# A change to a kernel

A Trainium2 kernel in Tile for eight cores. Each change is traced through the code before it is run; then its result is given, and at the end why.

## The inputs

From the reference program:

~~~python
D_MODEL = 1024
BATCH = 1
SEQ = 1024
DEPTH = 1
CHUNK = 64
Q_BLOCK = 128
MEM_LEN = 256
POOL_WIDTH = D_MODEL
POOL_WINDOWS = (2, 4, 8, 16)
POOL_GROUPS = len(POOL_WINDOWS)
POOL_GROUP_DIM = POOL_WIDTH // POOL_GROUPS
DIFF_HEADS = 8
DIFF_HEAD_DIM = 64
DIFF_WIDTH = DIFF_HEADS * 2 * DIFF_HEAD_DIM
LAMBDA_INIT_BASE = 0.8
LAMBDA_INIT_AMP = 0.6
LAMBDA_INIT_RATE = 0.3
REL_BUCKETS = 32
REL_MAX_DIST = 128
CROSS_HEADS = 4
CROSS_HEAD_DIM = D_MODEL // CROSS_HEADS
D_FF = 4 * D_MODEL
IN_WIDTH = POOL_WIDTH + 3 * DIFF_WIDTH
EPS = 1e-6
NEG_INF = -1e30
kernel_name = "hybrid_pool_diffattn_gated_encoder"
_drawn_inputs = setup_float32
def setup_float32(seed: int = 0) -> dict:
    key = jax.random.key(0)
    ks = jax.random.split(key, 32)
    f32 = jnp.float32
    def nrm(k, shape, fan_in):
        return jax.random.normal(k, shape, f32) * (fan_in ** -0.5)
    def gain(k, shape):
        return 1.0 + 0.05 * jax.random.normal(k, shape, f32)
    L = DEPTH
    return {
        "x": jax.random.normal(ks[0], (BATCH, SEQ, D_MODEL), f32),
        "mem": jax.random.normal(ks[1], (BATCH, MEM_LEN, D_MODEL), f32),
        "norm_mix_g": gain(ks[2], (L, D_MODEL)),
        "w_in": nrm(ks[3], (L, D_MODEL, IN_WIDTH), D_MODEL),
        "w_pool_group": nrm(ks[4], (L, POOL_GROUPS, POOL_GROUP_DIM, POOL_GROUP_DIM), POOL_GROUP_DIM),
        "pool_scale": gain(ks[5], (L, POOL_WIDTH)),
        "w_a_proj": nrm(ks[6], (L, POOL_WIDTH, D_MODEL), POOL_WIDTH),
        "lambda_q1": 0.1 * jax.random.normal(ks[7], (L, DIFF_HEAD_DIM), f32),
        "lambda_k1": 0.1 * jax.random.normal(ks[8], (L, DIFF_HEAD_DIM), f32),
        "lambda_q2": 0.1 * jax.random.normal(ks[9], (L, DIFF_HEAD_DIM), f32),
        "lambda_k2": 0.1 * jax.random.normal(ks[10], (L, DIFF_HEAD_DIM), f32),
        "subln_g": gain(ks[11], (L, 2 * DIFF_HEAD_DIM)),
        "rel_bias": 0.1 * jax.random.normal(ks[12], (REL_BUCKETS, DIFF_HEADS), f32),
        "w_b_proj": nrm(ks[13], (L, DIFF_WIDTH, D_MODEL), DIFF_WIDTH),
        "w_gate": nrm(ks[14], (L, D_MODEL, 2 * D_MODEL), D_MODEL),
        "b_gate": 0.01 * jax.random.normal(ks[15], (L, 2 * D_MODEL), f32),
        "w_out": nrm(ks[16], (L, D_MODEL, D_MODEL), D_MODEL),
        "norm_cross_g": gain(ks[17], (L, D_MODEL)),
        "norm_mem_g": gain(ks[18], (L, D_MODEL)),
        "w_cq": nrm(ks[19], (L, D_MODEL, D_MODEL), D_MODEL),
        "w_ckv": nrm(ks[20], (L, D_MODEL, 2 * D_MODEL), D_MODEL),
        "w_co": nrm(ks[21], (L, D_MODEL, D_MODEL), D_MODEL),
        "norm_mlp_g": gain(ks[22], (L, D_MODEL)),
        "w_ff1": nrm(ks[23], (L, D_MODEL, D_FF), D_MODEL),
        "w_ff2": nrm(ks[24], (L, D_FF, D_MODEL), D_FF),
        "final_norm_g": gain(ks[25], (D_MODEL,)),
    }
def setup_float32(seed=0):
    import zlib
    import numpy as np
    out = dict(_drawn_inputs(seed))
    spreads = {}
    factors = {'lambda_k1': 200.0,
     'lambda_q2': 8.0,
     'lambda_k2': 8.0,
     'subln_g': 2.698,
     'b_gate': 8.0,
     'norm_cross_g': 8.0,
     'norm_mem_g': 8.0,
     'lambda_q1': 64.0,
     'norm_mlp_g': 6.488}
    for name, (base, spread) in spreads.items():
        noise = np.random.default_rng([zlib.crc32(name.encode()), seed]).standard_normal(out[name].shape)
        drawn = base * np.exp(spread * noise) if base else spread * noise
        out[name] = __import__('jax').numpy.asarray(drawn.astype(out[name].dtype))
    for name, factor in factors.items():
        out[name] = (out[name] * factor).astype(out[name].dtype)
    return out
def setup_inputs():
    return {k: jnp.asarray(v).astype(jnp.bfloat16) for k, v in setup_float32(0).items()}
~~~

## The kernel

This version passes the check below. Parts that the changes do not touch are left out, as marked.

~~~python
import numpy as np
import concourse.bass as bass
from concourse import mybir
from concourse.replica_groups import get_cc_xor_peer_info
AX = ("core_a", "core_b", "hbm")
BF = mybir.dt.bfloat16
F16 = mybir.dt.float16
F32 = mybir.dt.float32
AF = mybir.ActivationFunctionType
ALU = mybir.AluOpType
XAX = mybir.AxisListType.X
EPS = 1e-6
# ... lines 13 to 53 left out
def kernel(tc, ins, outs):
    nc = tc.nc
    out = outs[0]
    V, S, T, P, SP = nc.vector, nc.scalar, nc.tensor, nc.gpsimd, nc.sync
    groups = [list(range(8))]
# ... lines 59 to 61 left out
    pid = nc.partition_id()
    x = ins["x"]
    w_in = ins["w_in"]
    def bcast(ap2d, n, parts=128):
        return bass.AP(ap2d.tensor, ap2d.offset, [[0, parts], [1, n]])
    def act(o, i, f=AF.Copy, **k):
        return S.activation(o, i, f, **k)
    def powr(o, ms, eps):
        act(o, ms, AF.Ln, bias=eps)
        act(o, o, AF.Exp, scale=-0.5)
    from contextlib import ExitStack
    es = ExitStack()
    with es:
        es.enter_context(tc.manual_schedule(engines={mybir.EngineType.SP}))
        W = es.enter_context(tc.sbuf_pool(name="W", bufs=6))
        K = es.enter_context(tc.sbuf_pool(name="K", bufs=1))
        dram = es.enter_context(tc.tile_pool(name="dram", bufs=1, space=bass.MemoryType.DRAM))
        S.preload_act_table_set("natural_log_exp_and_others")
        ident = K.tile([128, 128], F16, name="ident")
        identb = K.tile([128, 128], BF, name="identb")
        onesb = K.tile([128, 128], BF, name="onesb")
        V.memset(onesb[:], 1.0)
        epsc = K.tile([128, 1], F32, name="epsc")
        V.memset(epsc[:], EPS)
        rows = K.tile([64, 128], BF, name="rows")
        gT = K.tile([128, 64], F32, name="gT")
        xoT = K.tile([128, 8, 128], BF, name="xoT")
        poolA = K.tile([128, 8, 128], F16, name="poolA")
        gateA = K.tile([128, 16, 128], F16, name="gateA")
        oA = K.tile([128, 8, 128], F16, name="oA")
        gfB = K.tile([128, 1024], BF, name="gfB")
        pg = K.tile([128, 8, 256], BF, name="pg")
        tT = K.tile([128, 8, 128], F16, name="tT")
        ya = K.tile([128, 8, 128], F16, name="ya")
        xT = W.tile([128, 2, 8, 4, 128], F16, name="xT", tag="W")
        wa = W.tile([128, 8, 1024], BF, name="wa", tag="W")
        wb = W.tile([128, 8, 1024], BF, name="wb", tag="W")
        wo = W.tile([128, 8, 1024], BF, name="wo", tag="W")
        Ga = W.tile([128, 8, 8, 128], F16, name="Ga", tag="W")
        Va = W.tile([128, 8, 1024], F16, name="Va", tag="W")
        psS = es.enter_context(tc.psum_pool(name="psS", bufs=1))
        def mmt(shape=(128, 512), dt=F32):
            return psS.tile(list(shape), dt, name="mm", tag="mm", bufs=2)
        def dense_T(w, rhs, h):
            pt = mmt((128, 4, 128))
            for j in range(4):
                c0 = (h * 4 + j) * 128
                for d in range(8):
                    T.matmul(pt[:, j, :], lhsT=w[:, d, c0:c0 + 128], rhs=rhs[:, d, :], start=(d == 0), stop=(d == 7))
            return pt
        def load_ff1(j):
            SP.dma_start(f1[j][:], ins["w_ff1"][0, :, j * 1024:(j + 1) * 1024].rearrange("(t p) c -> p t c", p=128))
        with tc.sbuf_pool(name="A", bufs=1) as A:
            wst = A.tile([128, 4, 8, 128], BF, name="wst")
            wg = A.tile([128, 8, 256], BF, name="wg")
            wc = A.tile([128, 8, 768], BF, name="wc")
            wco = A.tile([128, 2, 1024], BF, name="wco")
            wcqT = A.tile([128, 2, 1024], BF, name="wcqT")
            xo = A.tile([128, 1024], BF, name="xo")
            mem = A.tile([128, 1024], BF, name="mem")
            xoN = A.tile([128, 8, 128], F16, name="xoN", tag="t1")
            mnT = A.tile([128, 8, 128], F16, name="mnT", tag="t2")
            ckT = A.tile([128, 2, 128], F16, name="ckT")
            cvT = A.tile([128, 2, 128], F16, name="cvT")
            Gr = A.tile([128, 8, 128], F16, name="Gr")
            Vr = A.tile([128, 1024], F16, name="Vr")
            pm = A.tile([128, 384], F16, name="pm")
            Bm = A.tile([128, 256], BF, name="Bm")
            qT = A.tile([128, 1024], F16, name="qT")
            kT = A.tile([128, 1024], F16, name="kT")
            vu = A.tile([128, 8, 256], F16, name="vu")
            gateT = A.tile([128, 8, 2, 128], F16, name="gateT")
            oS = A.tile([128, 8, 128], F16, name="oS")
            oSS = A.tile([128, 8], F32, name="oSS")
            ccs = ExitStack()
            cc = ccs.enter_context(tc.collective(replica_groups=groups, sems=7,
                                  shared_outs=[xT[:], poolA[:], gateA[:], oA[:], Ga[:], Va[:]]))
            def wslice(c):
                return w_in[0, :, bass.ds(pid * 128 + ((1, 2, 3, 0)[c] * 1024), 128)].rearrange("(t p) c -> p t c", p=128)
            def row_load(eng, i, nm):
                eng.dma_start(rows[i * 8:(i + 1) * 8, :], ins[nm][0, :].rearrange("(t p) -> t p", p=128))
            relb = A.tile([32, 1], BF, name="relb")
            ohs = A.tile([32, 512], F16, name="ohs")
            SP.dma_start(xo[:], x[0])
            S.dma_start(relb[:], ins["rel_bias"][:, :])
            S.dma_start(ohs[:], oh_c[:, :])
            S.dma_start(ident[:], id_c[:, :])
            row_load(S, 0, "norm_mix_g")
            P.memset(Bm[0:64, 192:256], -1e30)
            row_load(P, 3, "norm_mem_g")
            row_load(P, 2, "norm_cross_g")
            P.dma_start(rows[40:42, :], ins["b_gate"][0, :].rearrange("(t p) -> t p", p=128))
            P.dma_start(rows[42:43, :], ins["subln_g"][0:1, :])
            row_load(P, 1, "pool_scale")
            row_load(P, 4, "norm_mlp_g")
# ... lines 157 to 162 stand in the diff
            rbB = A.tile([32, 128], BF, name="rbB")
            V.tensor_copy(rbB[:], relb[:, 0:1].to_broadcast([32, 128]))
            T.matmul(fp[:], lhsT=rbB[:], rhs=ohs[:], start=True, stop=True)
            Fs = A.tile([128, 512], BF, name="Fs")
            V.tensor_copy(Fs[:], fp[:])
            fd = dram.tile([128, 512], BF, name="fd")
            S.dma_start(fd[:], Fs[:])
            fda = fd[:]
            def tok_norm(src, dstT, gcol, jk, name, on_act, sent=None):
                ss = A.tile([128, 2], F32, name=name + "s")
                if on_act:
                    act(jk, src[:], AF.Square, scale=1.0 / 32, accum_out=ss[:, 0:1])
                else:
                    V.scalar_tensor_tensor(jk, src[:], 1.0 / 1024, src[:], ALU.mult, ALU.mult, accum_out=ss[:, 0:1])
                powr(ss[:, 1:2], ss[:, 0:1], epsc[:, 0:1])
                xn = A.tile([128, 1024], F16, name="xn", tag="xn", bufs=2)
                V.tensor_scalar(xn[:], src[:], ss[:, 1:2], None, ALU.mult)
                for h in range(2):
                    pt = mmt((128, 4, 128), F16)
                    for d in range(4):
                        T.transpose(pt[:, d, :], xn[:, (h * 4 + d) * 128:(h * 4 + d + 1) * 128], ident[:])
                    V.tensor_tensor(dstT[:, h * 4:(h + 1) * 4, :], pt[:], gT[:, gcol + h * 4:gcol + h * 4 + 4].unsqueeze(2).to_broadcast([128, 4, 128]), ALU.mult)
                    if sent is not None:
                        sent(h)
            V.tensor_copy(identb[:], ident[:])
            rp = psS.tile([128, 8], BF, name="rp", tag="po")
            T.transpose(rp[:], rows[0:8, :], identb[0:8, 0:8])
            V.tensor_copy(gT[:, 0:8], rp[:])
            xinc = []
            def x_send(h):
                xinc.append(cc.remote_dma_broadcast_einops(xT[:, h].rearrange("p r t f -> p r (t f)"),
                                                           xoN[:, h * 4:(h + 1) * 4, :].rearrange("p t f -> p (t f)"),
                                                           remote_sem=cc.sems[5 + h], repeat="R p f -> S p R f"))
            tok_norm(xo, xoN, 0, wcqT[:, 0, :], "x", False, x_send)
            with tc.issue_after(cc.last_trigger.ins):
                P.memset(wc[0:1, 0, 256:257], 0.0)
            SP.dma_start(wc[:, :, 256:512], ins["w_ckv"][0, :, bass.ds(hh * 256 + 1024, 256)].rearrange("(t p) c -> p t c", p=128))
            for c in (2, 3):
                SP.dma_start(wst[:, c], wslice(c))
            S.dma_start(Bm[0:64, 0:192], bass.AP(fda.tensor, fda.offset + 127, [[511, 64], [1, 192]]))
            S.dma_start(Bm[64:128, :], bass.AP(fda.tensor, fda.offset + 127 + 64 * 511, [[511, 64], [1, 256]]))
            SP.dma_start(wc[:, :, 512:768], ins["w_cq"][0].rearrange("(t p) c -> p t c", p=128))
            SP.dma_start(wco[:], ins["w_co"][0].rearrange("(t p) c -> p t c", p=128))
            SP.dma_start(wg[:], ins["w_gate"][0].rearrange("(t p) c -> p t c", p=128))
            SP.dma_start(pg[:], ins["w_pool_group"][0].rearrange("g (t p) c -> p (g t) c", p=128))
            for w_, nm in ((wa, "w_a_proj"), (wb, "w_b_proj"), (wo, "w_out")):
                SP.dma_start(w_[:], ins[nm][0].rearrange("(t p) c -> p t c", p=128))
            SP.dma_start(gfB[:], bcast(ins["final_norm_g"][:], 1024))
            f1 = [W.tile([128, 8, 1024], BF, name="f1_0", tag="W")]
            load_ff1(0)
            for h in range(2):
                cc.wait_inc(cc.sems[5 + h], xinc[h], acquire=[xT[:, h]])
            rp2 = psS.tile([128, 64], BF, name="rp2", tag="po")
            T.transpose(rp2[:, 0:43], rows[0:43, :], identb[0:43, 0:43])
            V.tensor_copy(gT[:, 8:43], rp2[:, 8:43])
            V.tensor_scalar(gT[:, 16:24], gT[:, 16:24], 1.0 / 16.0, None, ALU.mult)
# ... lines 219 to 227 stand in the diff
                    for d in range(8):
                        T.matmul(pc[:, e, :], lhsT=wc[:, d, half * 256 + e * 128:half * 256 + (e + 1) * 128], rhs=mnT[:, d, :], start=(d == 0), stop=(d == 7))
                act((ckT, cvT)[half][:], pc[:, 0:2, :])
            def wcq_fill():
                for e in range(2):
                    pt = mmt((128, 1024), BF)
                    for d in range(8):
                        T.transpose(pt[:, d * 128:(d + 1) * 128], wc[:, d, 512 + e * 128:512 + (e + 1) * 128], identb[:])
                    act(wcqT[:, e, :], pt[:])
            def G_fill():
                for h in range(2):
                    pgm = mmt((128, 4, 128))
                    for d in range(4):
                        for e in range(2):
                            dd = h * 4 + d
                            T.matmul(pgm[:, d, :], lhsT=wcqT[:, e, dd * 128:(dd + 1) * 128], rhs=ckT[:, e, :], start=(e == 0), stop=(e == 1))
                    V.tensor_tensor(Gr[:, h * 4:(h + 1) * 4, :], pgm[:], gT[:, 16 + h * 4:20 + h * 4].unsqueeze(2).to_broadcast([128, 4, 128]), ALU.mult)
            def V_fill():
                for n in range(2):
                    pvm = mmt()
                    for e in range(2):
                        T.matmul(pvm[:], lhsT=cvT[:, e, :], rhs=wco[:, e, n * 512:(n + 1) * 512], start=(e == 0), stop=(e == 1))
                    act(Vr[:, n * 512:(n + 1) * 512], pvm[:])
            def G_send():
                incs[2] = cc.remote_dma_broadcast_einops(Ga[:].rearrange("p r t f -> p r (t f)"), Gr[:].rearrange("p t f -> p (t f)"),
                                                     remote_sem=cc.sems[2], repeat="R p f -> S p R f")
            def V_send():
                incs[3] = cc.remote_dma_broadcast_einops(Va[:], Vr[:], remote_sem=cc.sems[3], repeat="R p f -> S p R f")
            ckv_fill(0)
            def xo_fill():
                for h in range(2):
                    pt = mmt((128, 4, 128), BF)
                    for d in range(4):
                        T.transpose(pt[:, d, :], xo[:, (h * 4 + d) * 128:(h * 4 + d + 1) * 128], identb[:])
                    act(xoT[:, h * 4:(h + 1) * 4, :], pt[:])
            for hf in (1, 0):
                for c in range(2):
                    pq = mmt()
                    for d in range(8):
                        T.matmul(pq[:].rearrange("p (a b) -> p a b", a=4), lhsT=wst[:, c, d, :], rhs=xT[:, d // 4, hf * 4:(hf + 1) * 4, d % 4, :], start=(d == 0), stop=(d == 7))
                    if c == 0:
                        act(qT[:, hf * 512:(hf + 1) * 512], pq[:], scale=0.125)
                    else:
                        V.tensor_copy(kT[:, hf * 512:(hf + 1) * 512], pq[:])
            ls = A.tile([128, 8], F32, name="ls")
            lj = A.tile([128, 64], F32, name="lj")
            for i in range(2):
                V.tensor_tensor(lj[:], lv[:, 2 * i, :], lv[:, 2 * i + 1, :], ALU.mult)
                V.tensor_reduce(ls[:, i:i + 1], lj[:], XAX, ALU.add)
            act(ls[:, 2:4], ls[:, 0:2], AF.Exp)
            V.tensor_tensor(ls[:, 4:5], ls[:, 2:3], ls[:, 3:4], ALU.subtract)
            V.tensor_scalar(ls[:, 4:5], ls[:, 4:5], 0.2, None, ALU.add)
            V.scalar_tensor_tensor(ls[:, 5:6], ls[:, 4:5], -1.0, ls[:, 4:5], ALU.mult, ALU.max)
            V.tensor_scalar(ls[:, 5:6], ls[:, 5:6], 1.0, None, ALU.max)
            kap = A.tile([128, 4], F32, name="kap")
            V.reciprocal(kap[:, 0:1], ls[:, 5:6])
            V.scalar_tensor_tensor(kap[:, 1:2], ls[:, 4:5], -1.0, kap[:, 0:1], ALU.mult, ALU.mult)
            V.scalar_tensor_tensor(kap[:, 2:3], kap[:, 0:1], EPS, kap[:, 0:1], ALU.mult, ALU.mult)
            def vu_fill(t):
                pv = mmt((128, 2, 256))
                for j in range(2):
                    for d in range(8):
                        T.matmul(pv[:, j, :].rearrange("p (a c) -> p a c", a=2), lhsT=xT[:, d // 4, t + j, d % 4, :], rhs=wst[:, 2:4, d, :],
                                 start=(d == 0), stop=(d == 7))
                (act if t % 4 == 0 else V.tensor_copy)(vu[:, t:t + 2, :], pv[:])
            def pool_fill():
                for h in range(2):
                    pp = mmt((128, 4, 128))
                    for j in range(4):
                        i = h * 4 + j
                        T.matmul(pp[:, j, :], lhsT=vu[:, i, 128:256], rhs=pm[:, 128:256] if i == 0 else pm[:, 0:128], start=True, stop=(i == 0))
                        if i:
                            T.matmul(pp[:, j, :], lhsT=vu[:, i - 1, 128:256], rhs=pm[:, 256:384], start=False, stop=True)
                    act(poolT[:, h * 4:(h + 1) * 4, :], pp[:])
                incs[0] = cc.remote_dma_broadcast_einops(poolA[:], poolT[:], remote_sem=cc.sems[0], rearrange="R p S f -> S p R f")
            def gate_fill(j, hf):
                pgt = mmt()
                for d in range(8):
                    T.matmul(pgt[:].rearrange("p (a b) -> p a b", a=4), lhsT=wg[:, d, j * 128:(j + 1) * 128], rhs=xT[:, d // 4, hf * 4:(hf + 1) * 4, d % 4, :], start=(d == 0), stop=(d == 7))
                th = A.tile([128, 512], F32, name="th", bufs=2)
                V.tensor_scalar(th[:], pgt[:], gT[:, 40 + j:41 + j], -80.0, ALU.add, ALU.max)
                act(th[:], th[:], AF.Exp, scale=-1.0)
                act(th[:], th[:], AF.Ln, bias=1.0)
                act(gateT[:, hf * 4:(hf + 1) * 4, j, :], th[:].rearrange("p (a b) -> p a b", a=4), AF.Exp, scale=-1.0)
            def gate_send():
                incs[1] = cc.remote_dma_broadcast_einops(
                    gateA[:].rearrange("p (r j) f -> p r (j f)", j=2), gateT[:].rearrange("p s j f -> p s (j f)"),
                    remote_sem=cc.sems[1], rearrange="R p S f -> S p R f")
            st = {}
            incs = {}
            def arrive(i, t):
                cc.wait_inc(cc.sems[i], incs[i], acquire=[t[:]])
            poolT = A.tile([128, 8, 128], F16, name="poolT", tag="xn", bufs=2)
            oT = A.tile([128, 8, 128], F16, name="oT", tag="t1")
            def scores(i):
                L = 128 * (i + 1)
                mx = A.tile([128, 2], F32, name="mx", bufs=2)
                sm = A.tile([128, 2], F32, name="sm", bufs=2)
                ps_ = []
                for m in range(2):
                    sp = psS.tile([128, 1024], F32, name="sp", tag="sp", bufs=2)
                    lo = m * 64
                    b0 = max(0, L - 256)
                    for c0 in range(0, L, 512):
                        c1 = min(L, c0 + 512)
                        T.matmul(sp[:, c0:c1], lhsT=qT[lo:lo + 64, i * 128:(i + 1) * 128], rhs=kT[lo:lo + 64, c0:c1], start=True, stop=(c1 <= b0))
                    for blk in range(b0, L, 128):
                        o0 = 256 - (L - blk)
                        last = blk + 128 == L or (blk + 128) % 512 == 0
                        T.matmul(sp[:, blk:blk + 128], lhsT=identb[:], rhs=Bm[:, o0:o0 + 128], start=False, stop=last)
                    V.tensor_reduce(mx[:, m:m + 1], sp[:, 0:L], XAX, ALU.max, negate=True)
                    pp = A.tile([128, 1024], F16, name=f"p{m}", bufs=2)
                    act(pp[:, 0:L], sp[:, 0:L], AF.Exp, bias=mx[:, m:m + 1], accum_out=sm[:, m:m + 1])
                    ps_.append(pp)
                st[i] = (ps_, sm)
            def combine(i):
                L = 128 * (i + 1)
                pm_, sm = st[i]
                wv = A.tile([128, 2], F32, name="wv", bufs=2)
                V.reciprocal(wv[:], sm[:, 0:2])
                V.tensor_tensor(wv[:], wv[:], kap[:, 0:2], ALU.mult)
                aa = A.tile([128, 1024], F16, name="aa", bufs=2)
                V.tensor_scalar(pm_[1][:, 0:L], pm_[1][:, 0:L], wv[:, 1:2], None, ALU.mult)
                V.scalar_tensor_tensor(aa[:, 0:L], pm_[0][:, 0:L], wv[:, 0:1], pm_[1][:, 0:L], ALU.mult, ALU.add)
                at = psS.tile([128, 1024], F16, name="at", tag="at")
                for j in range(i + 1):
                    T.transpose(at[:, j * 128:(j + 1) * 128], aa[:, j * 128:(j + 1) * 128], ident[:])
                aT = A.tile([128, 1024], F16, name="aT", bufs=2)
                (act if i % 2 else V.tensor_copy)(aT[:, 0:L], at[:, 0:L])
                po = psS.tile([128, 512], F32, name="po", tag="po")
                for j in range(i + 1):
                    T.matmul(po[:, 0:128], lhsT=aT[:, j * 128:(j + 1) * 128], rhs=vu[:, j, 0:128], start=(j == 0), stop=(j == i))
                act(oS[:, i, :], po[:, 0:128], AF.Square, scale=128.0 ** -0.5, accum_out=oSS[:, i:i + 1])
                V.tensor_copy(oS[:, i, :], po[:, 0:128])
            def finish(lo):
                powr(oSS[:, lo:lo + 4], oSS[:, lo:lo + 4], kap[:, 2:3])
                on = A.tile([128, 4, 128], F16, name="on")
                V.tensor_tensor(on[:], oS[:, lo:lo + 4, :], oSS[:, lo:lo + 4].unsqueeze(2).to_broadcast([128, 4, 128]), ALU.mult)
                pt = mmt((128, 4, 128), F16)
                for j in range(4):
                    T.transpose(pt[:, j, :], on[:, j, :], ident[:])
                act(oT[:, lo:lo + 4, :], pt[:], scale=gT[:, 42:43])
            def group_fill():
                for h in range(2):
                    pt = mmt((128, 4, 128))
                    for j in range(4):
                        ct = h * 4 + j
                        g, dc = ct // 2, ct % 2
                        for c in range(2):
                            T.matmul(pt[:, j, :], lhsT=pg[:, 2 * g + c, dc * 128:(dc + 1) * 128], rhs=poolA[:, 2 * g + c, :], start=(c == 0), stop=(c == 1))
                    V.tensor_tensor(tT[:, h * 4:(h + 1) * 4, :], pt[:], gT[:, 8 + h * 4:12 + h * 4].unsqueeze(2).to_broadcast([128, 4, 128]), ALU.mult)
            def ya_fill(h):
                pt = dense_T(wa, tT, h)
                V.tensor_tensor(ya[:, h * 4:(h + 1) * 4, :], pt[:], gateA[:, h * 4:(h + 1) * 4, :], ALU.mult)
            scores(7)
            for t in range(0, 8, 2):
                vu_fill(t)
# ... lines 385 to 405 stand in the diff
            finish(4)
            group_fill()
            arrive(1, gateA)
            scores(2)
            combine(3)
# ... lines 411 to 425 stand in the diff
            load_ff1(1)
# ... lines 427 to 557 stand in the diff
~~~

## The check

Each version is built for the chip and then run in the instruction-level simulator with its race detector on. The run must end, and the outputs must be finite and agree with the reference within bounds. A version can fail by a data race, a semaphore race, a deadlock, NaN or inf, wrong values, a read of memory that it has not written, or a refusal by the build. The simulator fills memory that was never written with NaN and refuses most reads of bytes that still belong to an earlier tile. Tile gives a tile its slot at its first write; tiles of one tag take their slots in the order in which the code first writes them, while other ready work may be reordered; a deadlock over slots is found when the kernel is built.

## Change 1, to the kernel above

~~~diff
--- before.py
+++ after.py
@@ -157,6 +157,9 @@
             for c in (0, 1):
                 SP.dma_start(wst[:, c], wslice(c))
             SP.dma_start(mem[:], ins["mem"][0])
+            lv = A.tile([128, 4, 64], BF, name="lv")
+            for i, nm in enumerate(("lambda_q1", "lambda_k1", "lambda_q2", "lambda_k2")):
+                SP.dma_start(lv[:, i, :], bcast(ins[nm][0:1, :], 64))
             hh = pid // 2
             SP.dma_start(wc[:, :, 0:256], ins["w_ckv"][0, :, bass.ds(hh * 256, 256)].rearrange("(t p) c -> p t c", p=128))
             fp = psS.tile([128, 512], F32, name="fp", tag="po")
@@ -219,9 +222,6 @@
             V.tensor_scalar(gT[:, 42:43], gT[:, 42:43], 0.8, None, ALU.mult)
             tok_norm(mem, mnT, 24, wcqT[:, 1, :], "m", True)
             P.dma_start(pm[:], pm_c[bass.ds(pid * 128, 128), :])
-            lv = A.tile([128, 4, 64], BF, name="lv")
-            for i, nm in enumerate(("lambda_q1", "lambda_k1", "lambda_q2", "lambda_k2")):
-                P.dma_start(lv[:, i, :], bcast(ins[nm][0:1, :], 64))
             def ckv_fill(half):
                 pc = mmt((128, 4, 128))
                 for e in range(2):
@@ -385,21 +385,21 @@
             scores(6)
             combine(7)
             pool_fill()
+            gate_fill(0, 0)
+            gate_fill(0, 1)
+            scores(5)
+            combine(6)
+            gate_fill(1, 0)
+            gate_fill(1, 1)
+            gate_send()
+            scores(4)
+            combine(5)
             ckv_fill(1)
             wcq_fill()
-            scores(5)
-            combine(6)
             G_fill()
             V_fill()
             G_send()
             V_send()
-            gate_fill(0, 0)
-            gate_fill(0, 1)
-            scores(4)
-            combine(5)
-            gate_fill(1, 0)
-            gate_fill(1, 1)
-            gate_send()
             arrive(0, poolA)
             scores(3)
             combine(4)
@@ -411,15 +411,15 @@
             xo_fill()
             scores(1)
             combine(2)
-            ya_fill(0)
             scores(0)
             combine(1)
-            ya_fill(1)
+            ya_fill(0)
             combine(0)
             finish(0)
             arrive(2, Ga)
             arrive(3, Va)
             inc = cc.remote_dma_broadcast_einops(oA[:], oT[:], remote_sem=cc.sems[4], rearrange="R p S f -> S p R f")
+            ya_fill(1)
             f1.append(W.tile([128, 8, 1024], BF, name="f1_1", tag="W"))
             with tc.issue_after(cc.last_trigger.ins):
                 P.memset(f1[1][0:1, 0, 0:1], 0.0)
@@ -427,131 +427,169 @@
             cc.wait_inc(cc.sems[4], inc, acquire=[oA[:]])
             ccs.close()
         with tc.sbuf_pool(name="B", bufs=1, reuse_waits="tile") as B:
-            hnm = B.tile([128, 1024], F16, name="hnm")
+            hx = B.tile([128, 1026], F16, name="hx")
+            hnm = B.tile([128, 1026], F16, name="hnm")
             frec = B.tile([128, 1024], F16, name="frec")
-            oall = B.tile([128, 8, 1024], BF, name="oall")
-            P.memset(oall[:], 0.0)
-            cc2 = es.enter_context(tc.collective(replica_groups=groups, sems=3, shared_outs=[hnm[:], frec[:], oall[:]]))
+            uall = B.tile([128, 8, 2, 512], F16, name="uall")
+            rsall = B.tile([128, 8, 1], F32, name="rsall")
+            P.memset(uall[:], 0.0)
+            P.memset(rsall[:], 0.0)
+            cc2 = es.enter_context(tc.collective(replica_groups=groups, sems=5, shared_outs=[hnm[:], frec[:], uall[:], rsall[:]]))
+            PE_ = [mybir.EngineType.Pool]
             def to_mate(dst, src, sem):
-                for arm in tc.SwitchCoreId([mybir.EngineType.Pool], n=128):
+                for arm in tc.SwitchCoreId(PE_, n=128):
                     p = get_cc_xor_peer_info(arm.logical, 1)
                     cc2.remote_dma(dst, src, remote_sem=sem, pid=p.peer_pid, routing_id=p.peer_routing_id, dma_engine_mask=p.peer_dma_mask)
                     n = bin(p.peer_dma_mask).count("1")
                 cc2.wait_inc(sem, n, acquire=[dst])
+            def to_first(dst, src, sem):
+                for arm in tc.SwitchCoreId(PE_, n=128):
+                    r = arm.logical % 8
+                    if r:
+                        p = get_cc_xor_peer_info(arm.logical, r)
+                        cc2.remote_dma(dst(r), src, remote_sem=sem, pid=p.peer_pid, routing_id=p.peer_routing_id, dma_engine_mask=p.peer_dma_mask)
+                    else:
+                        P.tensor_copy(dst(0), src)
+            def first_arrives(tiles_sems):
+                nopt = B.tile([1, 1], F32, name="nopt", bufs=2)
+                for arm in tc.SwitchCoreId(PE_, n=128):
+                    if arm.logical % 8:
+                        P.memset(nopt[:], 0.0)
+                    else:
+                        tot = sum(bin(get_cc_xor_peer_info(arm.logical + q, q).peer_dma_mask).count("1") for q in range(1, 8))
+                        for t, sem in tiles_sems:
+                            cc2.wait_inc(sem, tot, acquire=[t])
             f2 = []
             def load_ff2(j):
                 t = W.tile([128, 8, 1024], BF, name=f"f2_{j}", tag="W")
                 SP.dma_start(t[:], ins["w_ff2"][0, j * 1024:(j + 1) * 1024, :].rearrange("(t p) c -> p t c", p=128))
                 f2.append(t)
+            def dense_O(w, rhs, h):
+                pt = mmt((128, 4, 128))
+                for dh in range(2):
+                    for j in range(4):
+                        c0 = (h * 4 + j) * 128
+                        for d in range(dh * 4, dh * 4 + 4):
+                            T.matmul(pt[:, j, :], lhsT=w[:, d, c0:c0 + 128], rhs=rhs[:, d, :], start=(j == 0 and d == 0), stop=(j == 3 and d == 7))
+                return pt
             mT = B.tile([128, 8, 128], F16, name="mT")
-            mt = B.tile([128, 8, 128], F32, name="mt")
+            mt = B.tile([128, 8, 128], F16, name="mt")
             for h in range(2):
                 pt = dense_T(wb, oA, h)
+                for q in range(2):
+                    sl = slice(h * 4 + q * 2, h * 4 + q * 2 + 2)
+                    V.tensor_tensor(mt[:, sl, :], pt[:, q * 2:q * 2 + 2, :], gateA[:, 8 + sl.start:8 + sl.stop, :], ALU.mult)
+                    V.tensor_tensor(mT[:, sl, :], mt[:, sl, :], ya[:, sl, :], ALU.add)
+            load_ff2(0)
+            h1 = B.tile([128, 8, 128], F16, name="h1")
+            sq = B.tile([128, 8, 128], BF, name="sq")
+            for h in range(2):
+                pt = dense_O(wo, mT, h)
                 sl = slice(h * 4, (h + 1) * 4)
-                V.tensor_tensor(mt[:, sl, :], pt[:], gateA[:, 8 + h * 4:12 + h * 4, :], ALU.mult)
-                V.tensor_tensor(mT[:, sl, :], mt[:, sl, :], ya[:, sl, :], ALU.add)
-            load_ff2(0)
-            def norm_T(hT, name, gcol=None):
-                sq = B.tile([128, 8, 128], BF, name=name + "sq", tag="sq")
-                hn = B.tile([128, 8, 128], F16, name=name)
-                rb = B.tile([128, 128], F32, name=name + "rb", tag="rb")
+                V.tensor_tensor(h1[:, sl, :], pt[:], xoT[:, sl, :], ALU.add)
+                act(sq[:, sl, :], h1[:, sl, :], AF.Square)
+            load_ff2(1)
+            def mean_sq(sq, out, p):
                 ps = psS.tile([128, 512], F32, name="ps", tag="po")
-                for h in range(2):
-                    act(sq[:, h * 4:(h + 1) * 4, :], hT[:, h * 4:(h + 1) * 4, :], AF.Square)
                 for d in range(8):
-                    T.matmul(ps[:, 0:128], lhsT=onesb[:], rhs=sq[:, d, :], start=(d == 0), stop=(d == 7))
-                act(rb[:], ps[:, 0:128], AF.Ln, scale=1.0 / 1024, bias=epsc[:, 0:1])
-                act(rb[:], rb[:], AF.Exp, scale=-0.5)
-                for d in range(8):
-                    if gcol is None:
-                        V.tensor_tensor(hn[:, d, :], hT[:, d, :], rb[:], ALU.mult)
-                    else:
-                        V.scalar_tensor_tensor(hn[:, d, :], hT[:, d, :], gT[:, gcol + d:gcol + d + 1], rb[:], ALU.mult, ALU.mult)
-                return hn
-            h1 = B.tile([128, 8, 128], F32, name="h1")
-            for h in range(2):
-                pt = dense_T(wo, mT, h)
-                V.tensor_tensor(h1[:, h * 4:(h + 1) * 4, :], pt[:], xoT[:, h * 4:(h + 1) * 4, :], ALU.add)
-            load_ff2(1)
-            hn1 = norm_T(h1, "hn1")
-            sc = psS.tile([128, 1024], F32, name="sp", tag="sp", bufs=2)
-            for n in range(2):
-                for d in range(8):
-                    T.matmul(sc[:, n * 512:(n + 1) * 512].rearrange("p (r f) -> p r f", r=4), lhsT=hn1[:, d, :], rhs=Ga[:, n * 4:(n + 1) * 4, d, :], start=(d == 0), stop=(d == 7))
+                    T.matmul(ps[:, 0:1], lhsT=sq[:, d, :], rhs=onesb[:, 0:1], start=(d == 0), stop=(d == 7))
+                act(out, ps[:, 0:1], AF.Ln, scale=1.0 / 1024, bias=epsc[:, 0:1])
+                act(out, out, AF.Exp, scale=p)
+            rs1 = B.tile([128, 1], F32, name="rs1")
             cmx = B.tile([128, 4], F32, name="cmx")
             csm = B.tile([128, 4], F32, name="csm")
             cp = B.tile([128, 1024], F16, name="cp")
             pT = B.tile([128, 8, 128], F16, name="pT")
-            V.tensor_reduce(cmx[:], sc[:].rearrange("p (h m) -> p h m", h=4), XAX, ALU.max)
-            V.tensor_scalar(cmx[:], cmx[:], -1.0, None, ALU.mult)
-            for h in range(4):
-                act(cp[:, h * 256:(h + 1) * 256], sc[:, h * 256:(h + 1) * 256], AF.Exp, bias=cmx[:, h:h + 1], accum_out=csm[:, h:h + 1])
-            V.reciprocal(csm[:], csm[:])
-            for h in range(4):
-                V.tensor_scalar(cp[:, h * 256:(h + 1) * 256], cp[:, h * 256:(h + 1) * 256], csm[:, h:h + 1], None, ALU.mult)
-            for h in range(2):
+            sc = psS.tile([128, 1024], F32, name="sp", tag="sp", bufs=2)
+            for n in range(2):
+                for d in range(8):
+                    T.matmul(sc[:, n * 512:(n + 1) * 512].rearrange("p (r f) -> p r f", r=4), lhsT=h1[:, d, :], rhs=Ga[:, n * 4:(n + 1) * 4, d, :], start=(d == 0), stop=(d == 7))
+                if n == 0:
+                    mean_sq(sq, rs1[:], -0.5)
+                hs = slice(n * 2, n * 2 + 2)
+                V.tensor_reduce(cmx[:, hs], sc[:, n * 512:(n + 1) * 512].rearrange("p (h m) -> p h m", h=2), XAX, ALU.max, negate=True)
+                V.tensor_scalar(cmx[:, hs], cmx[:, hs], rs1[:, 0:1], None, ALU.mult)
+                for h in range(n * 2, n * 2 + 2):
+                    act(cp[:, h * 256:(h + 1) * 256], sc[:, h * 256:(h + 1) * 256], AF.Exp, bias=cmx[:, h:h + 1], scale=rs1[:, 0:1], accum_out=csm[:, h:h + 1])
+                V.reciprocal(csm[:, hs], csm[:, hs])
+                for h in range(n * 2, n * 2 + 2):
+                    V.tensor_scalar(cp[:, h * 256:(h + 1) * 256], cp[:, h * 256:(h + 1) * 256], csm[:, h:h + 1], None, ALU.mult)
                 pt = mmt((128, 4, 128), F16)
                 for j in range(4):
-                    T.transpose(pt[:, j, :], cp[:, (h * 4 + j) * 128:(h * 4 + j + 1) * 128], ident[:])
-                act(pT[:, h * 4:(h + 1) * 4, :], pt[:])
-            h2 = B.tile([128, 8, 128], F32, name="h2")
-            h2h = B.tile([128, 8, 128], F16, name="h2h")
-            for h in range(2):
-                pt = dense_T(Va, pT, h)
-                sl = slice(h * 4, (h + 1) * 4)
-                V.tensor_tensor(h2[:, sl, :], pt[:], h1[:, sl, :], ALU.add)
-            V.tensor_copy(h2h[:], h2[:])
-            hn2 = norm_T(h2, "hn2", 32)
-            to_mate(hnm[:], hn2[:].rearrange("p t f -> p (t f)"), cc2.sems[0])
+                    T.transpose(pt[:, j, :], cp[:, (n * 4 + j) * 128:(n * 4 + j + 1) * 128], ident[:])
+                act(pT[:, n * 4:n * 4 + 2, :], pt[:, 0:2, :])
+                V.tensor_copy(pT[:, n * 4 + 2:n * 4 + 4, :], pt[:, 2:4, :])
+            vo = psS.tile([128, 8, 128], F32, name="vo", tag="sp", bufs=2)
+            for kh in range(2):
+                for j in range(8):
+                    for k in range(kh * 4, kh * 4 + 4):
+                        T.matmul(vo[:, j, :], lhsT=Va[:, k, j * 128:(j + 1) * 128], rhs=pT[:, k, :], start=(k == 0 and j % 4 == 0), stop=(k == 7 and j % 4 == 3))
+            h2 = B.tile([128, 8, 128], F16, name="h2")
+            sq2 = B.tile([128, 8, 128], BF, name="sq2", tag="sq")
+            for q in range(4):
+                sl = slice(q * 2, q * 2 + 2)
+                V.tensor_tensor(h2[:, sl, :], vo[:, sl, :], h1[:, sl, :], ALU.add)
+                for d in (q * 2, q * 2 + 1):
+                    V.tensor_scalar(hx[:, d * 128:(d + 1) * 128], h2[:, d, :], gT[:, 32 + d:33 + d], None, ALU.mult)
+                act(sq2[:, sl, :], h2[:, sl, :], AF.Square)
+            rsq = hx[:, 1024:1026].bitcast(F32)
+            rsm = hnm[:, 1024:1026].bitcast(F32)
             fT = B.tile([128, 2, 16, 128], BF, name="fT")
             fo = [psS.tile([128, 1024], F32, name="sp", tag="sp", bufs=2) for _ in range(2)]
-            def ff1(who, rhs):
-                for b in range(4):
-                    pt = mmt((128, 4, 128))
-                    w = f1[b // 2]
-                    for j in range(4):
-                        c0 = ((b % 2) * 4 + j) * 128
-                        for d in range(8):
-                            T.matmul(pt[:, j, :], lhsT=w[:, d, c0:c0 + 128], rhs=rhs[:, d * 128:(d + 1) * 128], start=(d == 0), stop=(d == 7))
-                    rl = B.tile([128, 4, 128], BF, name="rl", bufs=2)
-                    act(rl[:], pt[:], AF.Relu)
-                    V.tensor_tensor(fT[:, who, b * 4:(b + 1) * 4, :], rl[:], rl[:], ALU.mult)
-            def ff2(who, k0, k1, start, stop):
-                for n in range(2):
-                    for k in range(k0, k1):
-                        T.matmul(fo[who][:, n * 512:(n + 1) * 512], lhsT=fT[:, who, k, :], rhs=f2[k // 8][:, k % 8, n * 512:(n + 1) * 512],
-                                 start=(start and k == k0), stop=(stop and k == k1 - 1))
-            ff1(0, hn2[:].rearrange("p t f -> p (t f)"))
-            ff1(1, hnm[:])
-            ff2(0, 0, 4, True, False)
-            ff2(1, 0, 16, True, True)
+            def ff1(who, rhs, b):
+                pt = dense_O(f1[b // 2], rhs, b % 2)
+                rl = B.tile([128, 4, 128], BF, name="rl", bufs=2)
+                act(rl[:], pt[:], AF.Relu)
+                V.tensor_tensor(fT[:, who, b * 4:(b + 1) * 4, :], rl[:], rl[:], ALU.mult)
+            def ff2(who, n, k0, k1):
+                for k in range(k0, k1):
+                    T.matmul(fo[who][:, n * 512:(n + 1) * 512], lhsT=fT[:, who, k, :], rhs=f2[k // 8][:, k % 8, n * 512:(n + 1) * 512],
+                             start=(k == 0), stop=(k == 15))
+            own = hx[:, 0:1024].rearrange("p (t f) -> p t f", t=8)
+            mate = hnm[:, 0:1024].rearrange("p (t f) -> p t f", t=8)
+            ff1(0, own, 0)
+            mean_sq(sq2, rsq, -1.0)
+            to_mate(hnm[:], hx[:], cc2.sems[0])
+            for b in (1, 2, 3):
+                ff1(0, own, b)
+            h2t = B.tile([128, 1024], F16, name="h2t")
+            tp = psS.tile([128, 1024], F16, name="at", tag="at")
+            for d in range(8):
+                T.transpose(tp[:, d * 128:(d + 1) * 128], h2[:, d, :], ident[:])
+            V.tensor_copy(h2t[:], tp[:])
+            for b in range(4):
+                ff1(1, mate, b)
+            for n in range(2):
+                ff2(0, n, 0, 4)
             fpart = B.tile([128, 1024], F16, name="fpart")
-            act(fpart[:, 0:512], fo[1][:, 0:512])
-            V.tensor_copy(fpart[:, 512:1024], fo[1][:, 512:1024])
+            for n in range(2):
+                ff2(1, n, 0, 16)
+                V.tensor_scalar(fpart[:, n * 512:(n + 1) * 512], fo[1][:, n * 512:(n + 1) * 512], rsm[:, 0:1], None, ALU.mult)
             to_mate(frec[:], fpart[:], cc2.sems[1])
+            h2f = B.tile([128, 1024], F16, name="h2f")
+            V.tensor_tensor(h2f[:], h2t[:], frec[:], ALU.add)
+            fs = B.tile([128, 4], F32, name="fs")
+            fj = B.tile([128, 512], BF, name="fj")
+            hf = B.tile([128, 2, 512], F16, name="hf")
+            u = [B.tile([128, 512], F16, name=f"u{n}") for n in range(2)]
             for n in range(2):
-                for d in range(4):
-                    c0 = (n * 4 + d) * 128
-                    T.matmul(fo[0][:, c0:c0 + 128], lhsT=h2h[:, n * 4 + d, :], rhs=ident[:], start=False, stop=False)
-            ff2(0, 4, 16, False, False)
-            for n in range(2):
-                T.matmul(fo[0][:, n * 512:(n + 1) * 512], lhsT=ident[:], rhs=frec[:, n * 512:(n + 1) * 512], start=False, stop=True)
-            fs = B.tile([128, 4], F32, name="fs")
-            fj = B.tile([128, 1024], BF, name="fj", tag="sq")
-            for n in range(2):
-                act(fj[:, n * 512:(n + 1) * 512], fo[0][:, n * 512:(n + 1) * 512], AF.Square, scale=1.0 / 32, accum_out=fs[:, n:n + 1])
+                ff2(0, n, 4, 16)
+                sl = slice(n * 512, (n + 1) * 512)
+                V.scalar_tensor_tensor(hf[:, n, :], fo[0][:, sl], rsq[:, 0:1], h2f[:, sl], ALU.mult, ALU.add)
+                act(fj[:], hf[:, n, :], AF.Square, scale=1.0 / 32, accum_out=fs[:, n:n + 1])
+                V.tensor_tensor(u[n][:], hf[:, n, :], gfB[:, sl], ALU.mult)
+                if n == 0:
+                    to_first(lambda r: uall[:, r, 0, :], u[0][:], cc2.sems[2])
             V.tensor_tensor(fs[:, 2:3], fs[:, 0:1], fs[:, 1:2], ALU.add)
             act(fs[:, 3:4], fs[:, 2:3], AF.Ln, bias=epsc[:, 0:1])
             act(fs[:, 3:4], fs[:, 3:4], AF.Exp, scale=-0.5)
-            ob = B.tile([128, 1024], BF, name="ob")
-            V.scalar_tensor_tensor(ob[:], fo[0][:], fs[:, 3:4], gfB[:], ALU.mult, ALU.mult)
-            for arm in tc.SwitchCoreId([mybir.EngineType.Pool], n=128):
-                r = arm.logical % 8
-                if r:
-                    p = get_cc_xor_peer_info(arm.logical, r)
-                    cc2.remote_dma(oall[:, r, :], ob[:], remote_sem=cc2.sems[2], pid=p.peer_pid, routing_id=p.peer_routing_id, dma_engine_mask=p.peer_dma_mask)
-                else:
-                    P.tensor_copy(oall[:, 0, :], ob[:])
-                    tot = sum(bin(get_cc_xor_peer_info(arm.logical + q, q).peer_dma_mask).count("1") for q in range(1, 8))
-                    cc2.wait_inc(cc2.sems[2], tot, acquire=[oall[:]])
-            SP.dma_start(out=out[0].rearrange("(r p) f -> p r f", p=128), in_=oall[:])
+            to_first(lambda r: rsall[:, r, :], fs[:, 3:4], cc2.sems[3])
+            to_first(lambda r: uall[:, r, 1, :], u[1][:], cc2.sems[4])
+            oall = B.tile([128, 8, 2, 512], BF, name="oall")
+            outr = out[0].rearrange("(r p) (n f) -> p r n f", p=128, n=2)
+            for n in range(2):
+                first_arrives([(uall[:, :, 0, :], cc2.sems[2]), (rsall[:], cc2.sems[3])] if n == 0 else [(uall[:, :, 1, :], cc2.sems[4])])
+                for h in range(2):
+                    for r in range(h * 4, h * 4 + 4):
+                        V.tensor_scalar(oall[:, r, n, :], uall[:, r, n, :], rsall[:, r, :], None, ALU.mult)
+                    SP.dma_start(out=outr[:, h * 4:h * 4 + 4, n, :], in_=oall[:, h * 4:h * 4 + 4, n, :])
~~~

### Trace

1. The hunks.
- Hunk 1/2: the `lv` loads move from `P.dma_start` after `tok_norm(mem…)` to `SP.dma_start` after the `mem` load.
- Hunk 3: `gate_fill`, `gate_send`, `ckv_fill(1)`, `wcq_fill`, `G_fill` and the sends change order among `scores`/`combine` (PSUM tag `mm`, sems 1 to 3).
- Hunk 4: `ya_fill(0)` moves behind `combine(1)`, and `ya_fill(1)` behind the `oA` send, before `f1_1`.
- Hunk 5: the B part is rewritten: `hx`/`hnm` 1026 wide with a bitcast F32 tail, `uall`, `rsall`, five sems, `to_first`, `first_arrives`, `dense_O`, `mean_sq`, deferred norms, and a per-half output.

2. `lv`. Is it written before it is read, and can SP block in front of it? `bcast(ins[nm][0:1, :], 64)` gives [128,64], equal to `lv[:, i, :]`; i=0..3 cover all four rows. SP is manually ordered, and these four loads stand before `load_ff1(0)`, the first SP load that needs a recycled W slot. The reader `V.tensor_tensor(lj[:], lv[:, 2 * i, :]…)` comes much later in the code. The load reaches the reader.

3. Reordering in A. Does any wait now precede its send? `gate_send` sets `incs[1]`, and `G_send`/`V_send` set `incs[2]` and `incs[3]`. `arrive(0)`, `arrive(1)`, `arrive(2)`, `arrive(3)` all still come later, on distinct semaphores. `ckv_fill(1)` → `cvT` precedes `V_fill`; `wcq_fill` precedes `G_fill`. The `p0`/`p1` tags (bufs=2) see scores 7, 6, combine 7, scores 5, combine 6, scores 4, combine 5, so never three live. Each `mm` tile is evacuated within its own helper.

4. W slots. Six slots hold `xT, wa, wb, wo, Ga, Va`. `f1_0` needs `xT` freed, which happens after the last `gate_fill`, now earlier. `f1_1` needs `wa`: the last reader is `ya_fill(1)`, written before `f1.append(...)`. Could `P.memset(f1[1]…)` wait in a circle? It waits on TensorE for `ya_fill(1)`, which needs `tT` (`group_fill`), `gateA` (`arrive(1)`), and an `mm` slot freed by VectorE. None needs a Pool instruction behind the memset. `f2_0` follows the `wb` use and `f2_1` the `wo` use; both fit.

5. `dense_O`. Does `start=(j == 0 and d == 0)` corrupt columns j=1..3? `pt` is 4·128·4 = 2048 bytes, one bank. The first matmul clears the whole bank's bits on all four quadrants. j=1, d=0 (start False) finds clear bits and overwrites; j=1, d=4 in `dh=1` adds. The Trainium skill's PSUM page names this idiom: `first_mm` only on the first matmul, with disjoint columns. Could j=1 overtake j=0? Both write one bank of `pt`, where Tile keeps queue order between two TensorE instructions, and j=0 is written first; TensorE completes matmuls in program order. In `vo`, 4096 bytes span two banks: j=0 opens bank 0 and j=4 opens bank 1, at k=0. Last: j=7, k=7 stops. All eight terms k are summed.

6. Other PSUM tags. `mm` 2 + `sp` 2×2 + `at` 1 + `po` 1 = 8 banks. The sixteen score tiles put `sc` in one `sp` slot, `vo` in the other; `fo[0]`'s first write waits for `sc`'s readers, `fo[1]`'s for `vo`'s. In `ff2`, `start=(k == 0)`: `ff2(0, n, 0, 4)` opens each bank, `ff2(1, n, 0, 16)` uses the other slot, and `ff2(0, n, 4, 16)` adds k=4..15. Nothing reopens a bank between. `tp` is 2048 bytes F16 in `at`.

7. Bank collision: `act(pT…, pt[:, 0:2, :])` and `V.tensor_copy(pT…, pt[:, 2:4, :])` read one bank from two engines. The Trainium skill's PSUM page says even read with read collides. Tile serializes a same-bank pair of two engines within a tensor, so the second waits. `sc` is split by bank per n, and the mean-square tile is in `po`.

8. Algebra. `mean_sq(sq, rs1, -0.5)`: `lhsT=sq[:, d, :]` is features by tokens, times one column of ones, so `ps[:, 0:1]` is per token, summed over d=0..7. `sc` rows are tokens, so `scale=rs1[:, 0:1]` with bias −max·rs1 (rs1 positive, `negate=True`) is the old softmax. For the MLP, relu(r·z)² = r²·relu(z)²; `mean_sq(sq2, rsq, -1.0)` gives r². `hx` holds `h2·g`, `fpart` is scaled by the sender's copy `rsm` of the mate's r², and `hf = fo[0]·rsq + h2f`. Each core has 2048 of 4096 hidden features; the mate's part comes in `frec`. The residual is counted once, via `h2t`. `u` is `hf·gfB`, and `rsall` multiplies at the end. This matches.

9. Range in F16. `h2·g` is in the tens with g about 6.5, the squares of the relu of its `ff1` products go to BF `fT`, and the sums stay in F32 PSUM. `frec`, `hf` and `u` are in the tens to hundreds. No overflow is visible, and rounding near 2⁻¹¹ sits below the BF weights and the BF output.

10. The bitcast tail. Columns 1024:1026 start at byte 2048, a multiple of 4, and form one F32 per partition. ScalarE writes `rsq` before `to_mate(hnm[:], hx[:], …)`; V has written columns 0..1023 for d=0..7. So the send reads only written bytes, and `acquire=[hnm[:]]` covers `rsm` and `mate`. Operand rules: `V.scalar_tensor_tensor(hf…, fo[0], rsq, h2f)` and `vo + h1` each take one PSUM tensor. GpSimd copies only SBUF (`u`, `fs`).

11. Semaphores in the gather. `sems=5`: 0 and 1 for mates, 2 for `u[0]`, 3 for `fs`, 4 for `u[1]`. Senders r=1..7 each add popcount(mask) on core 0's semaphore, and core 0 waits for `tot`, the sum over q=1..7. No semaphore is shared by two messages. r=0 copies locally; r=3 writes `uall[:, 3, 0, :]`, and slots are disjoint. Do sends precede waits? On Pool, all three `to_first` calls stand before both `first_arrives`, so no circle.

12. Reads of `uall`. On core 0, V's read for n=0 follows `acquire` of `uall[:, :, 0, :]` and `rsall[:]`; for n=1, of `uall[:, :, 1, :]`. Do remote writes race the `P.memset`s? These stand before the collective is entered with both tiles in `shared_outs`. On other cores nothing arrives and V reads the memset zeros, finite. `nopt` is memset in each nonzero arm and never read; the two calls have two slots. How the builder treats a tile first written inside an arm is not shown.

13. Reuse of sources. `u[0]`, `u[1]`, `fpart` are written once; `hx` and `fs[:, 3:4]` are not rewritten after their sends. `sq2` shares tag `sq` and waits for `mean_sq(sq…)`, whose matmuls come earlier. `fj` is reused in ScalarE only.

14. Space. B: `hx`, `hnm`, `frec` 6152; `uall` and `oall` 32768; seven 2048 tiles 14336; `fT` 8192; `rl` 2048; `h2t`, `fpart`, `h2f` 6144; `fj`, `hf`, `u` 5120: about 74.8 KB. The A tiles printed sum to about 90 KB and are gone by then, so the peak stays in A, which only moves `lv`.

15. Output. `outr[:, h * 4:h * 4 + 4, n, :]` is [128,4,512], equal to `oall[:, h * 4:h * 4 + 4, n, :]`; n=0,1 and h=0,1 cover all rows and columns, each after its four `V.tensor_scalar`.

16. Weighing. No fault was found. The riskiest new access is VectorE's read of `uall` and `rsall` filled by seven remote cores, closed by `cc2.wait_inc(sem, tot, acquire=[t])` on separate semaphores. What remains is the small [128,1] remote transfer and the `nopt` tile in the arms, which rest on the builder. The forecast is that the version will pass.

Verdict before the run: it passes the check (chance of passing: 77 in 100).

### Result

The version produced NaN or inf.

~~~text
concourse.bass_interp.WorkerFailure: Worker process crashed during simulation: 2 (exit code 1), 3 (exit code 1), 5 (exit code 1), 7 (exit code 1)
Worker 2 raised bass_rust.NonfiniteError: hx_988 has 5 nan elements, 0.003807261208576998%
(The other workers' errors are in this exception's `raised`, and on stderr.)
~~~

## Trying a fix

Worker 2's message counts 5 NaN elements in `hx`; 0.003807261208576998% of 128·1026 = 131328 F16 elements is exactly 5. Columns 0 to 1023 hold `h2` times the gain. Columns 1024:1026 hold the two halves of one F32, written through `rsq = hx[:, 1024:1026].bitcast(F32)`. Read as F16, as in `to_mate(hnm[:], hx[:], …)`, the low mantissa half is a NaN pattern for about one value in 32, or 4 in 128 partitions; the high half of a moderate r² cannot be one. The bitcast line set this off. The repair must keep r² in F32 locally and send a numeric F16 value. Converting it keeps one message and one semaphore; a separate F32 send would need another message. The receiving `rsm` has the same slip.

~~~diff
--- before.py
+++ after.py
@@ -533,6 +533,6 @@
                     V.tensor_scalar(hx[:, d * 128:(d + 1) * 128], h2[:, d, :], gT[:, 32 + d:33 + d], None, ALU.mult)
                 act(sq2[:, sl, :], h2[:, sl, :], AF.Square)
-            rsq = hx[:, 1024:1026].bitcast(F32)
-            rsm = hnm[:, 1024:1026].bitcast(F32)
+            rsq = B.tile([128, 1], F32, name="rsq")
+            rsm = B.tile([128, 1], F32, name="rsm")
             fT = B.tile([128, 2, 16, 128], BF, name="fT")
             fo = [psS.tile([128, 1024], F32, name="sp", tag="sp", bufs=2) for _ in range(2)]
@@ -549,5 +549,6 @@
             mate = hnm[:, 0:1024].rearrange("p (t f) -> p t f", t=8)
             ff1(0, own, 0)
-            mean_sq(sq2, rsq, -1.0)
+            mean_sq(sq2, rsq[:], -1.0)
+            V.tensor_copy(hx[:, 1024:1026], rsq[:, 0:1].to_broadcast([128, 2]))
             to_mate(hnm[:], hx[:], cc2.sems[0])
             for b in (1, 2, 3):
@@ -563,4 +564,5 @@
                 ff2(0, n, 0, 4)
             fpart = B.tile([128, 1024], F16, name="fpart")
+            V.tensor_copy(rsm[:], hnm[:, 1024:1025])
             for n in range(2):
                 ff2(1, n, 0, 16)
~~~

Every F16 element of `hx` is now a converted number, and both tail columns are written before the send. The copy into `rsm` reads `hnm` after its acquire. F16 rounds the mate's r² by at most about 2⁻¹¹, and r² near 0.01 to 1 stays in normal range. Two [128, 1] tiles add little space. What remains is a fault hidden behind the first, most likely in the gather arms or in accuracy; passing is the likelier outcome. Chance of passing: 82 in 100.

The patched version passed the check.

The run confirms that a tail of converted F16 numbers removes the NaN and that the rest of change 1 passes with it; it was not run on a chip. The patch removes the NaN patterns that the check reports, though by the copy reading given below a chip would carry them as plain bytes. The word "must" in the try is too strong: keeping r² in F32 and sending it in a message of its own, on a further semaphore, would also keep F32 words out of F16 reads. Nor is the F32 read through `rsm` itself at fault; it would return the word as sent, and only the F16 view of those columns holds NaN patterns. The patch gives up F32 precision in the mate's copy of r² and adds a VectorE copy before the send and another before `fpart`. The run did not test the `rsm` hunk alone, and the code shows no further place to mend.

## Why change 1 failed

The percentage decides the type: it counts `hx` as F16 elements, so finiteness was tested in the type of its declaration. Before the change the sent tiles, such as `hn2`, held only converted numbers, and no F32 word was viewed as F16.

On a chip the failing version's send copies F16 to F16 bytes without a cast and `rsm` reads the same word back, so only the checker objects (not run).

The trace in hindsight. Step 10 stopped too early. "So the send reads only written bytes" is true, but the step checked only alignment and who wrote the tail, and did not ask whether those bytes are finite in the type that reads them. The F16 declaration, the F32 bitcast and the whole-tile `hx[:]` in `to_mate` were all printed.

Step 9 weighed F16 range only for real F16 values and left the tail out.

Step 11 treated `first_arrives` as Pool waits that could block sends. By default `cc.wait_inc` executes nothing; it makes this core's later accesses to the acquired buffers wait. The conclusion that no circle forms there stands, for that reason. Step 12's order on VectorE likewise comes from that declaration: a read after the join waits for the largest total over the arms.

The trace named no second fault, and the patched version showed none.

To carry over. When a change packs an F32 value into an F16 tile through a bitcast, check every access that reads those columns as F16, a whole-tile send included: the simulator tests finiteness in that type, and the low half of an F32 word can be an F16 NaN.
